# A change to a kernel

A Trainium2 kernel in raw Bass. Each change is traced through the code before it is run; then its result is given, and at the end why.

## The inputs

From the reference program:

~~~python
D_MODEL = 1024
BATCH = 1
SEQ = 512
DEPTH = 1
DEC_BATCH = 1
DEC_SEQ = 64
PAST_LEN = 1024
CHUNK = 64
N_Q_HEADS = 8
N_KV_HEADS = 2
GQA = N_Q_HEADS // N_KV_HEADS
HEAD_DIM = 64
WINDOW = 128
WINDOW_BLOCKS = WINDOW // CHUNK
BAND = (WINDOW_BLOCKS + 1) * CHUNK
ATT_CACHE = min(WINDOW, PAST_LEN)
ROPE_DIM = HEAD_DIM // 4
ROPE_THETA = 500000.0
ATT_WIDTH = N_Q_HEADS * HEAD_DIM
KV_WIDTH = N_KV_HEADS * HEAD_DIM
SSM_GROUP = 16
SSM_WIDTH = D_MODEL // 2
N_SSM_GROUPS = SSM_WIDTH // SSM_GROUP
SSM_STATE = 64
MIX_WIDTH = ATT_WIDTH + SSM_WIDTH
IN_WIDTH = ATT_WIDTH + 2 * KV_WIDTH + SSM_WIDTH
N_MEM = 256
CA_HEADS = 4
CA_HEAD_DIM = 128
CA_WIDTH = CA_HEADS * CA_HEAD_DIM
N_EXPERT_GROUPS = 4
EXPERTS_PER_GROUP = 8
N_EXPERTS = N_EXPERT_GROUPS * EXPERTS_PER_GROUP
TOP_K = 2
D_EXPERT = 512
MOE_BLOCK = 256
EPS = 1e-6
NEG = -1e30
F32 = jnp.float32
kernel_name = 'hymba_style_streaming_swa_s5_hmoe_step'
~~~

The reference program's inputs, by name, type and shape:

~~~text
x_prompt: float32 [1, 512, 1024]
x_sample: float32 [1, 64, 1024]
cache_attn_k: float32 [1, 1, 128, 2, 64]
cache_attn_v: float32 [1, 1, 128, 2, 64]
state_ssm_re: float32 [1, 1, 32, 64]
state_ssm_im: float32 [1, 1, 32, 64]
cache_mem_k: float32 [1, 1, 256, 4, 128]
cache_mem_v: float32 [1, 1, 256, 4, 128]
mem_prompt: float32 [1, 256, 1024]
norm_mix: float32 [1, 1024]
w_in: float32 [1, 1024, 1280]
q_norm: float32 [1, 64]
k_norm: float32 [1, 64]
attn_sink: float32 [1, 8]
ssm_lambda_re: float32 [1, 32, 64]
ssm_lambda_im: float32 [1, 32, 64]
ssm_log_dt: float32 [1, 32]
ssm_b_re: float32 [1, 32, 64, 16]
ssm_b_im: float32 [1, 32, 64, 16]
ssm_c_re: float32 [1, 32, 16, 64]
ssm_c_im: float32 [1, 32, 16, 64]
ssm_d: float32 [1, 32, 16]
ssm_w_glu: float32 [1, 32, 16, 16]
ssm_b_glu: float32 [1, 32, 16]
norm_attn_out: float32 [1, 512]
norm_ssm_out: float32 [1, 512]
w_out: float32 [1, 1024, 1024]
norm_cross: float32 [1, 1024]
norm_mem: float32 [1, 1024]
w_cq: float32 [1, 1024, 512]
w_ck: float32 [1, 1024, 512]
w_cv: float32 [1, 1024, 512]
cq_norm: float32 [1, 128]
ck_norm: float32 [1, 128]
w_co: float32 [1, 512, 1024]
norm_ffn: float32 [1, 1024]
w_router_group: float32 [1, 1024, 4]
b_router_group: float32 [1, 4]
w_router_expert: float32 [1, 1024, 32]
b_router_expert: float32 [1, 32]
w_e_gate: float32 [1, 32, 1024, 512]
w_e_up: float32 [1, 32, 1024, 512]
w_e_down: float32 [1, 32, 512, 1024]
~~~

## The kernel

This version passes the check below. Parts that the changes do not touch are left out, as marked.

~~~python
import math
import numpy as np
DM, SEQ, DEC, PAST = 1024, 512, 64, 1024
NTOK = SEQ + DEC
P = 128
T = 5
HD, NQ, NKV = 64, 8, 2
ROPE = 16
NG, SG, SN = 32, 16, 64
NPAIR = NG // 2
L = 8
NCH_P, NCH_S = SEQ // L, DEC // L
NCH = NCH_P + NCH_S
# ... lines 14 to 20 left out
ROWS = [P, P, P, P, DEC]
TOK0 = [0, 128, 256, 384, 512]
# ... lines 23 to 31 stand in the diff
       'ssm_d', 'ssm_w_glu', 'ssm_b_glu', 'norm_attn_out', 'norm_ssm_out', 'w_out', 'norm_cross',
       'norm_mem', 'w_cq', 'w_ck', 'w_cv', 'cq_norm', 'ck_norm', 'w_co', 'norm_ffn', 'w_router_group',
       'b_router_group', 'w_router_expert', 'b_router_expert', 'w_e_gate', 'w_e_up', 'w_e_down']
OUTS = [('y_prompt', (1, SEQ, DM)), ('y_sample', (1, DEC, DM)),
# ... lines 36 to 38 left out
        ('attn_k_sample', (1, 1, DEC, 2, 64)), ('attn_v_sample', (1, 1, DEC, 2, 64)),
        ('ssm_re_sample', (1, 1, NG, SN)), ('ssm_im_sample', (1, 1, NG, SN))]
def constants():
    ident = np.eye(P, dtype=np.float32)
    tri = np.triu(np.ones((P, P), np.float32), 1)
    inv = 500000.0 ** (-np.arange(0, ROPE, 2, dtype=np.float32) / ROPE)
    rope = np.zeros((P, T, 2, 16), np.float32)
    for t in range(T):
        pos = (TOK0[t] + np.arange(P)) if t < 4 else (PAST + np.arange(P))
        ang = (pos.astype(np.float32)[:, None] * inv[None, :].astype(np.float32)).astype(np.float32)
        c, s = np.cos(ang), np.sin(ang)
        rope[:, t, 0] = np.concatenate([c, c], 1)
        rope[:, t, 1] = np.concatenate([-s, s], 1)
    mask = np.zeros((P, P + 2 * P), np.float32)
    for b in (0, 64):
        mask[b, 0:64] = 1.0
        mask[b + 1, 64:128] = 1.0
        mask[b, P + 192:P + 256] = -1e30
        mask[b + 1, P:P + 64] = -1e30
    row = np.concatenate([np.arange(4, 0, -1), np.arange(8, 0, -1), 64 * np.arange(1, 9),
                          64 * np.arange(NEXP), 64 * (31 - np.arange(NEXP)), np.arange(N_OVF)])
    row = np.broadcast_to(row.astype(np.float32)[None], (P, row.size))
    return {'c_ident': ident, 'c_tri': tri, 'c_rope': rope.reshape(P, -1), 'c_mask': mask,
            'c_row': np.ascontiguousarray(row)}
CONSTS = constants()
def build(nc, A):
# ... lines 65 to 70 left out
    with ExitStack() as ctx:
# ... lines 72 to 89 left out
        xT = view(wide, 0, 8, NTOK)
# ... lines 91 to 93 left out
        w_in = view(slot[0], 0, 8, 1280)
        usb = view(slot[0], 10240, 512)
# ... lines 96 to 99 left out
        uc = view(slot[0], 0, 8, 512)
        yc = uc
        ucg = view(slot[0], 6400, NG, P)
# ... lines 103 to 113 left out
        w_cq = view(slot[0], 4096, 8, 512)
        w_co = view(slot[0], 8192, 4, DM)
        WB = view(slot[1], 0, 2, NPAIR, P)
        GLU = view(slot[1], 0, NG, P)
        Wt = view(slot[1], 4096, 2, NPAIR, P)
        M = view(slot[1], 8192, NG, P)
# ... lines 120 to 148 left out
        x1T = view(wide, 0, 8, P)
        qc = view(wide, 1024, 512)
# ... lines 151 to 153 left out
        oT = view(wide, 4096, 4, P)
# ... lines 155 to 174 left out
        gqk = sb("gqk", [P, 2, 64])
        gcol = sb("gcol", [P, 42])
        sinkr = sb("sinkr", [P, 2, 8])
        tiny = sb("tiny", [P, 192])
        ssm_s = sb("ssm_s", [P, 24, NPAIR])
# ... lines 180 to 186 left out
        mixT = xT
        g_mix, g_cross, g_mem = gcol[:, 0:8], gcol[:, 8:16], gcol[:, 16:24]
        g_ao, g_so, g_cq = gcol[:, 24:28], gcol[:, 28:32], gcol[:, 32:33]
        g_ffn = gcol[:, 34:42]
        bank = [ctx.enter_context(nc.psum_tensor(f"bank{b}", [P, 512], F32)) for b in range(8)]
# ... lines 192 to 202 left out
        S = {n: sem(n) for n in names}
        block = ctx.enter_context(nc.Block())
        @block.sync
        def _(sp):
# ... lines 207 to 220 left out
            for t in range(T):
                r = ROWS[t]
                sp.wait_ge(S['u_sent'], t + 1)
# ... lines 224 to 229 left out
            sp.wait_ge(S['proj_ps'], T)
            ld(uc[0:NCH, :, :], u_dram.rearrange("(c s) n -> c s n", s=L), 'uc_ld')
            sp.wait_ge(S['qk_ready'], 5)
# ... lines 233 to 239 stand in the diff
                       Kt[32 * r:32 * r + 16, :, :, 0:P - s * SG].rearrange("p g a n -> p (g a) n"), 'm_ready')
            sp.wait_ge(S['b_ps'], 6)
            ld(w_out_a[:, :, :], A['w_out'][0, 0:512, :].rearrange("(p k) n -> p k n", k=4), 'ld_wout')
            sp.wait_ge(S['cleared'], 1)
            for h in range(4):
                cols = slice(256 * h, 256 * h + 256)
                ld(slots_in[0:24 * P, cols].rearrange("(b p) n -> p b n", p=P),
                   zero[:, :].unsqueeze(1).to_broadcast([P, 24, 256]), 'zero_done')
# ... lines 248 to 332 left out
        def _(pool):
# ... lines 334 to 356 left out
            e = lambda z: z.unsqueeze(3).to_broadcast(shp)
            f = lambda z: z.unsqueeze(2).to_broadcast(shp)
            V4 = [V[:, i].rearrange("p a (n m) -> p a n m", m=SG) for i in range(2)]
            t4 = pooltmp.rearrange("p (a n m) -> p a n m", a=NPAIR, n=9)
            tt(t4, e(powj[:, 1]), f(CT[:, 1]), ALU.mult)
            tt(V4[0], e(powj[:, 0]), f(CT[:, 0]), ALU.mult)
            tt(V4[0], V4[0], t4, ALU.add)
            tt(t4, e(powj[:, 1]), f(CT[:, 0]), ALU.mult)
# ... lines 365 to 370 stand in the diff
            link(pool.tensor_copy(ES, SN_))
            def square():
# ... lines 373 to 395 left out
            for i in range(2):
# ... lines 397 to 404 stand in the diff
                ld(GLU[s * SG:s * SG + SG, :, s * SG:s * SG + SG],
                   A['ssm_w_glu'][0].rearrange("g p q -> p g q"), 'ld_glu')
# ... lines 407 to 423 left out
            for c in range(2):
                pool.indirect_dma_start(
                    out=slots_in, out_offset=bass.IndirectOffsetOnAxis(ap=idx[0:DEC, 5 * c + 4:5 * c + 5], axis=0),
                    in_=h3[4][0:DEC, :], in_offset=None).then_inc(S['sc_done0'], 16)
            pool.wait_ge(S['sc_done0'], 64)
            pool.wait_ge(S['sc_done1'], 96)
            def load_x(b, j, waited):
                if waited is not None:
                    pool.wait_ge(S['xgt_ps'], waited)
                    pool.nop()
                pool.dma_start(xg[j][0:CAP, :], slots_in[bass.ds(b * CAP, CAP), :]).then_inc(S[f'xg_ld{j}'], 16)
# ... lines 435 to 440 left out
            load_x(0, 0, None)
# ... lines 442 to 451 stand in the diff
            pool.wait_ge(S['y_out1'], 32 * 16)
# ... lines 453 to 469 left out
        def _(pe):
            def tr(out, in_, n, s=None):
                i = pe.transpose(out, in_, ident[0:n, 0:n])
                if s:
                    i.then_inc(S[s], 1)
                return i
# ... lines 476 to 483 left out
            def c_transposes(a):
# ... lines 485 to 487 left out
                else:
                    pe.wait_ge(S['c_sb'], 1)
# ... lines 490 to 492 left out
            def x_transposes(t):
                r = ROWS[t]
                pe.wait_ge(S[f'ld_x{t}'], 16)
                xv = x[:, t, :].rearrange("p (q k) -> p k q", k=8)
                for h in range(2):
                    if t:
                        pe.wait_ge(S['xt_sb'], 2 * (t - 1) + h + 1)
                    for k in range(4):
                        m = tr(bank[h][:, r * k:r * k + r], xv[0:r, 4 * h + k, :], r)
                    m.then_inc(S['xt_ps'], 1)
            def project(t):
                r = ROWS[t]
# ... lines 505 to 518 stand in the diff
                    pe.wait_ge(S['qk_ready'], n + 1)
                    if n:
                        pe.wait_ge(S['qkt_sb'], n)
                    for i in range(4):
                        tr(bank[5][:, P * i:P * i + r], qk[0:r, P * i:P * i + P], r)
                else:
                    r = P
# ... lines 526 to 544 stand in the diff
                    if g2 == 0:
                        pe.wait_ge(S['wt_sb'], 8)
                    else:
                        pe.wait_ge(S['k_sb'], 1)
                    rows = slice(64 * g2, 64 * g2 + 64)
                    for pr in range(NPAIR):
                        a, r = divmod(pr, 4)
                        out = bank[7][32 * r:32 * r + 16, P * a:P * a + P]
                        pe.matmul(out, Bb[rows, 0, pr, :], V[rows, 0, pr, 0:P], start=True, stop=False)
                        m = pe.matmul(out, Bb[rows, 1, pr, :], V[rows, 1, pr, 0:P], start=False, stop=True)
                    m.then_inc(S['k_ps'], 1)
            def ssm_bank(u):
# ... lines 557 to 563 stand in the diff
                        pe.wait_ge(S['u_sb'], u - 1)
                    for o in range(lo, hi):
                        g = 2 * (o % 16) + o // 16
                        m = tr(ssm_bank(u)[:, (o - lo) * NCH:(o - lo + 1) * NCH],
                               ucg[0:NCH, g, :], NCH)
                    m.then_inc(S['u_ps'], 1)
            def b_matmuls():
                pe.wait_ge(S['u_sb'], 6)
                for u, (lo, hi) in enumerate(UNITS):
                    if u >= 2:
                        pe.wait_ge(S['b_sb'], u - 1)
                    for o in range(lo, hi):
                        a, pr = divmod(o, NPAIR)
# ... lines 577 to 582 left out
            def y_matmuls():
# ... lines 584 to 586 left out
                for u, (lo, hi) in enumerate(UNITS):
                    if u >= 2:
                        pe.wait_ge(S['y_sb'], u - 1)
                    for o in range(lo, hi):
                        g2, pr = divmod(o, NPAIR)
# ... lines 592 to 626 left out
            def my_transposes():
                for u in range(8):
# ... lines 629 to 634 left out
                    for i in range(4):
                        m = tr(ssm_bank(u)[:, NCH * i:NCH * i + NCH], yc[0:NCH, 4 * th + i, P * k:P * k + P], NCH)
                    m.then_inc(S['my_ps'], 1)
# ... lines 638 to 645 stand in the diff
                    par, kv = divmod(b, 2)
                    rows = slice(64 * par, 64 * par + 64)
                    if i:
                        pe.wait_ge(S['pt_sb'], 4 * (i - 1) + b + 1)
                    if i < 4:
                        for s in range(2):
                            pe.matmul(bank[b][:, 256 * s:256 * s + w], maskb[rows, 0:P],
                                      maskb[rows, P + 256 - w:P + 256], start=s == 0, stop=False, skip_group_check=True)
                    for s in range(2):
                        m = pe.matmul(bank[b][0:r, 256 * s:256 * s + w], qT[rows, 2 * kv + s, TOK0[i]:TOK0[i] + r],
                                      kT[rows, kv, k0:k0 + w], start=i == 4 and s == 0, stop=s == 1,
                                      skip_group_check=True)
                m.then_inc(S['s_ps'], 1)
# ... lines 659 to 682 left out
            def att_transposes(i):
# ... lines 684 to 686 left out
                for k in range(4):
                    m = tr(bank[5][:, r * k:r * k + r], av[0:r, k, :], r)
                m.then_inc(S['at_ps'], 1)
            def out_attention(t):
                r = ROWS[t]
                if t == 0:
                    pe.wait_ge(S['ld_wout'], 16)
# ... lines 694 to 700 stand in the diff
                r = ROWS[t]
# ... lines 702 to 705 left out
                if t >= 2:
# ... lines 707 to 713 stand in the diff
                if a == 0:
# ... lines 715 to 717 left out
                for h in range(2):
                    for k in range(4):
                        m = tr(bank[2 * a + h][:, P * k:P * k + P], mxv[:, 4 * h + k, :], P)
# ... lines 721 to 743 left out
            def cross_q(t):
# ... lines 745 to 750 left out
                for h in range(2):
                    for k in range(4):
                        m = tr(bank[h][:, r * k:r * k + r], xv[0:r, 4 * h + k, :], r)
                    m.then_inc(S['xt_ps'], 1)
                pe.wait_ge(S['ld_wcq'], 16)
# ... lines 756 to 762 stand in the diff
                pe.wait_ge(S['cqn'], t + 1)
# ... lines 764 to 766 left out
                for h in range(CAH):
                    m = tr(bank[3][:, P * h:P * h + r], qc[0:r, P * h:P * h + P], r)
# ... lines 769 to 775 left out
            def cross_out(t):
# ... lines 777 to 794 left out
                pe.wait_ge(S['co_sb'], t + 1)
# ... lines 796 to 802 stand in the diff
                r = ROWS[t]
# ... lines 804 to 807 left out
                for h in range(2):
                    for k in range(4):
                        m = tr(bank[2 + h][:, r * k:r * k + r], xv[0:r, 4 * h + k, :], r)
# ... lines 811 to 817 left out
            def counts():
                pe.wait_ge(S['oh_ready'], 1)
# ... lines 820 to 848 stand in the diff
            att_transposes(0)
            out_attention(0)
            att_out(1)
            scores(2)
# ... lines 853 to 966 left out
        def _(act):
            def cp(out, in_, s, **kw):
                return act.activation(out, in_, ACT.Identity if kw else ACT.Copy, **kw).then_inc(S[s], 1)
# ... lines 970 to 979 left out
            for a, n in ((0, 'ssm_c_re'), (1, 'ssm_c_im')):
                for d in range(2):
# ... lines 982 to 999 stand in the diff
                act.wait_ge(S['rms'], 1)
# ... lines 1001 to 1007 stand in the diff
                if t == 4:
                    act.wait_ge(S['kout'], 32)
                act.activation(qk[0:r, 0:512], bank[2][0:r, :], ACT.Identity, scale=rt_)
                act.activation(qk[0:r, 512:640], bank[3][0:r, 0:128], ACT.Identity, scale=rt_).then_inc(S['proj_sb'], 1)
            def qkt_evac(n):
                act.wait_ge(S['qk_ps'], n + 1)
                if n < 5:
                    r = ROWS[n]
                    act.activation(qT[:, :, TOK0[n]:TOK0[n] + r],
                                   bank[5][:, :].rearrange("p (a b) -> p a b", a=4)[:, :, 0:r], ACT.Copy)
                    kc = KCOL[n]
# ... lines 1019 to 1039 stand in the diff
                for r in range(4):
# ... lines 1041 to 1055 stand in the diff
                    act.activation(dst[:, lo * NCH:hi * NCH], bank[6 + u % 2][:, 0:(hi - lo) * NCH], ACT.Copy).then_inc(S[s], 1)
            def att_exp(i):
# ... lines 1058 to 1066 left out
            def pt_evac(i):
# ... lines 1068 to 1070 left out
                for b in range(4):
# ... lines 1072 to 1075 left out
                    if i == 4:
                        act.activation(PT[:, 4 * b:4 * b + 4:2, 0:r], ps[:, 0:4:2, 0:r], ACT.Copy)
                        act.activation(PT[0:64, 4 * b + 1:4 * b + 4:2, 0:r], ps[0:64, 1:4:2, 0:r], ACT.Copy
                                       ).then_inc(S['pt_sb'], 1)
                    elif i == 0:
                        act.activation(PT[:, 4 * b:4 * b + 4:2, 0:r], ps[:, 0:4:2, 0:r], ACT.Copy).then_inc(S['pt_sb'], 1)
                    else:
                        act.activation(PT[:, 4 * b:4 * b + 4, :], ps, ACT.Copy).then_inc(S['pt_sb'], 1)
            def att_squares(i):
# ... lines 1085 to 1093 stand in the diff
            att_exp(1)
            pt_evac(1)
# ... lines 1096 to 1103 left out
            act.activation(finrow[0:16, :], bank[6][0:16, :], ACT.Copy).then_inc(S['fin_sb'], 1)
            act.wait_ge(S['z_sb'], 6)
            act.activation(Z, Z, ACT.Tanh, scale=0.5).then_inc(S['ssm_act'], 1)
# ... lines 1107 to 1128 left out
            for u in range(8):
# ... lines 1130 to 1132 left out
                act.activation(dst, bank[6 + u % 2][:, 0:4 * NCH].rearrange("p (t c) -> p c t", t=4), ACT.Identity,
                               scale=g_so[:, k:k + 1]).then_inc(S['my_sb'], 1)
            act.wait_ge(S['rms'], 2)
            for a in range(2):
                act.wait_ge(S['mk_ps'], a + 1)
                act.activation(mkt[a], bank[4 + a][:, :], ACT.Identity, scale=tiny[:, 68 + a:69 + a]).then_inc(S['mk_sb'], 1)
# ... lines 1139 to 1144 left out
            def mkT_evac(n):
# ... lines 1146 to 1148 left out
                act.activation(mkT[:, :, P * n:P * n + P], bank[4 + n % 2][:, :].rearrange("p (a b) -> p a b", a=4),
                               ACT.Copy).then_inc(S['mkT_sb'], 1)
# ... lines 1151 to 1156 left out
            for a in range(2):
                act.wait_ge(S['mv_ps'], a + 1)
                act.activation(mv[:, a, :], bank[6 + a][:, :], ACT.Identity, scale=tiny[:, 68 + a:69 + a]).then_inc(S['mv_sb'], 1)
            mkT_evac(2)
            mkT_evac(3)
            def cross_q(t):
                r = ROWS[t]
# ... lines 1164 to 1170 stand in the diff
                act.activation(qcT[:, :, 0:r], bank[3][:, :].rearrange("p (a b) -> p a b", a=4)[:, :, 0:r], ACT.Identity,
                               scale=gcol[:, 33:34]).then_inc(S['cqT_sb'], 1)
# ... lines 1173 to 1211 left out
            act.wait_ge(S['rms'], 4)
            for t in range(4):
                act.activation(h3[t], x[:, t, :], ACT.Identity, scale=tiny[:, 85 + t:86 + t]).then_inc(S['h3a'], 1)
            act.wait_ge(S['asked'], 2)
            act.activation(rt[:, RT_EG:RT_EG + 20], rt[:, RT_EG:RT_EG + 20], ACT.Exp).then_inc(S['answered'], 1)
            act.wait_ge(S['asked'], 3)
            act.activation(rt[:, RT_D:RT_D + 5], rt[:, RT_D:RT_D + 5], ACT.Exp).then_inc(S['answered'], 1)
            def expert(jj, b):
                act.wait_ge(S['xgt_ps'], b + 1)
                act.activation(xgT[jj].rearrange("p a b -> p (a b)"), bank[jj][:, :], ACT.Copy).then_inc(S['xgt_sb'], 1)
# ... lines 1222 to 1224 left out
                act.activation(act1, bank[2 + jj][:, 0:256], ACT.Tanh, scale=0.5).then_inc(S['silu'], 1)
# ... lines 1226 to 1228 left out
                act.activation(hT.rearrange("p a b -> p (a b)"), bank[4][:, 0:256], ACT.Copy).then_inc(S['ht_sb'], 1)
            act.wait_ge(S['slots_ready'], 1)
            act.wait_ge(S['sc_done0'], 32)
            act.activation(h3[4][0:DEC, :], x[0:DEC, 4, :], ACT.Identity, scale=tiny[0:DEC, 89:90]).then_inc(S['h3a'], 1)
# ... lines 1233 to 1241 left out
            with act.Fori(0, N_OVF - 1) as k:
                with act.If(novf > k + 1):
                    act.wait_ge(S['xgt_ps'], k + 34)
                    act.activation(xgT[0].rearrange("p a b -> p (a b)"), bank[0][:, :], ACT.Copy).then_inc(S['xgt_sb'], 1)
                    act.wait_ge(S['gu_used'], k + 34)
                    act.wait_ge(S['hact_ready'], k + 33)
                    act.activation(act1, bank[2][:, 0:256], ACT.Tanh, scale=0.5).then_inc(S['silu'], 1)
                    act.wait_ge(S['ht_ps'], k + 34)
                    act.wait_ge(S['dn_used'], k + 33)
                    act.activation(hT.rearrange("p a b -> p (a b)"), bank[4][:, 0:256], ACT.Copy).then_inc(S['ht_sb'], 1)
# ... lines 1252 to 1263 left out
        def _(v):
# ... lines 1265 to 1275 left out
            def rsqrt(out, in_, scale, rows, n, s=None):
                a, y, t_ = rs_v[0:rows, 0:n], rs_y[0:rows, 0:n], rs_t[0:rows, 0:n]
                ts(a, in_, scale, EPS, ALU.mult, ALU.add)
                ts(y.bitcast(I32), a.bitcast(I32), -0.5, 1597463007.0, ALU.mult, ALU.add)
                for i in range(3):
                    stt(t_, y, -0.5, y, ALU.mult, ALU.mult)
                    tt(t_, t_, a, ALU.mult)
                    if i < 2 or s is None:
# ... lines 1284 to 1293 stand in the diff
            link(v.tensor_copy(smrow[0:32, 768:896].rearrange("p (a b) -> p a b", a=8),
# ... lines 1295 to 1300 stand in the diff
            v.tensor_copy(g_so, bank[7][:, 192:196]).then_inc(S['sm'], 1)
            def constants():
                v.wait_ge(S['ld_const'], 16 * 12)
                link(v.tensor_copy(trib[:, 0:P], trif))
                v.memset(trib[:, P:2 * P], 1.0)
                link(v.tensor_copy(maskb[:, :], maskf[:, :]))
                ts(gqk[:, 0, :], gqk[:, 0, :], HD ** -0.5, None, ALU.mult)
                ts(gcol[:, 33:34], gcol[:, 32:33], CAD ** -0.5, None, ALU.mult)
                link(v.tensor_copy(sinkr[:, 1, :].rearrange("p (a b) -> p a b", a=2),
                                   sinkr[:, 0, :].rearrange("p (b a) -> p a b", a=2)))
                v.nop().then_inc(S['cst'], 1)
# ... lines 1312 to 1315 left out
            def ssm_scalars():
# ... lines 1317 to 1335 left out
                v.tensor_scalar(COSA, W2, -1.0, math.pi / 2, ALU.mult, ALU.add).then_inc(S['asked'], 1)
# ... lines 1337 to 1350 left out
                v.wait_ge(S['answered'], 1)
# ... lines 1352 to 1384 left out
                v.wait_ge(S['c_sb'], 2)
# ... lines 1386 to 1399 left out
            def c_evac(a):
# ... lines 1401 to 1404 left out
                v.tensor_scalar(CT[64:128, a], ps[64:128, :, 1, :], f_, None, ALU.mult).then_inc(S['c_sb'], 1)
            def ssm_wb():
                shp = [P, NPAIR, L, SG]
                e = lambda z: z.unsqueeze(3).to_broadcast(shp)
                f = lambda z: z.unsqueeze(2).to_broadcast(shp)
                o4 = [WB[:, i].rearrange("p a (n m) -> p a n m", m=SG) for i in range(2)]
                t4 = wbtmp.rearrange("p (a n m) -> p a n m", a=NPAIR, n=L)
                tt(t4, e(powr[:, 1]), f(Bb[:, 1]), ALU.mult)
                tt(o4[0], e(powr[:, 0]), f(Bb[:, 0]), ALU.mult)
                tt(o4[0], o4[0], t4, ALU.subtract)
# ... lines 1415 to 1430 stand in the diff
                tt(sq[0:r, :], qk[0:r, :], qk[0:r, :], ALU.mult)
                link(v.tensor_reduce(tiny[0:r, 90:100], sq[0:r, :].rearrange("p (a b) -> p a b", a=10), AX.X, ALU.add))
                rsqrt(tiny[0:r, 100:110], tiny[0:r, 90:100], 1.0 / HD, r, 10)
                q3 = qk[0:r, :].rearrange("p (a b) -> p a b", a=10)
                s3 = sq[0:r, :].rearrange("p (a b) -> p a b", a=10)
                tt(s3, q3, tiny[0:r, 100:110].unsqueeze(2).to_broadcast([r, 10, HD]), ALU.mult)
                v.tensor_tensor(q3[:, 0:8], s3[:, 0:8], gqk[0:r, 0:1, :].to_broadcast([r, 8, HD]), ALU.mult)
                tt(q3[:, 8:10], s3[:, 8:10], gqk[0:r, 1:2, :].to_broadcast([r, 2, HD]), ALU.mult)
                cc = rope[0:r, t, 0:1, :].to_broadcast([r, 10, 16])
                s_lo = rope[0:r, t, 1:2, 0:8].to_broadcast([r, 10, 8])
                s_hi = rope[0:r, t, 1:2, 8:16].to_broadcast([r, 10, 8])
# ... lines 1442 to 1444 left out
                tt(s3[:, :, 0:16], q3[:, :, 0:16], cc, ALU.mult)
# ... lines 1446 to 1461 stand in the diff
            qk_norm(1)
            xt_evac(4)
            qk_norm(2)
            qk_norm(3)
            qk_norm(4)
            v.wait_ge(S['uc_ld'], 16)
            v.tensor_copy(ucg[0:NCH].rearrange("p (g b) (s q) -> p b g s q", b=2, q=SG)[:, 0],
                          uc[0:NCH].rearrange("p s (g b q) -> p b g s q", b=2, q=SG)[:, 0]).then_inc(S['ucg'], 1)
            Br, Bi = Bst[:, 0], Bst[:, 1]
            fl = lambda z: z.rearrange("p a b -> p (a b)")
            Tc, Ts, Brf, Bif = fl(Trot[:, 0]), fl(Trot[:, 1]), fl(Br), fl(Bi)
# ... lines 1473 to 1479 stand in the diff
                    tt(W2, mi, b_, ALU.mult)
# ... lines 1481 to 1513 left out
            def z_add():
                bv = Db[:, 1, :].rearrange("p (a g) -> p g a", g=2)
                for u, (lo, hi) in enumerate(UNITS):
# ... lines 1517 to 1519 left out
                    v.tensor_tensor(Z[:, lo * NCH:hi * NCH].rearrange("p (a c) -> p a c", a=n),
                                    bank[6 + u % 2][:, 0:n * NCH].rearrange("p (a c) -> p a c", a=n),
                                    bv[:, g2, a0:a0 + n].unsqueeze(2).to_broadcast([P, n, NCH]), ALU.add).then_inc(S['z_sb'], 1)
# ... lines 1523 to 1565 left out
            def att_T(i):
                r = ROWS[i]
                v.wait_ge(S['at_ps'], i + 1)
                v.tensor_tensor(mixT[:, 0:4, TOK0[i]:TOK0[i] + r],
                                bank[5][:, 0:4 * r].rearrange("p (a b) -> p a b", a=4),
                                g_ao.unsqueeze(2).to_broadcast([P, 4, r]), ALU.mult).then_inc(S['at_sb'], 1)
            def x1_add(n):
                half, t = divmod(n, T)
                b = 4 if half == 0 else 2 * (t % 2)
                r = ROWS[t]
# ... lines 1576 to 1582 stand in the diff
            att_denominator(0)
# ... lines 1584 to 1628 left out
            def mk_norm(a):
# ... lines 1630 to 1638 left out
                v.tensor_tensor(mk3, ms3, gck[:, :].unsqueeze(1).to_broadcast([P, CAH, CAD]), ALU.mult).then_inc(S['mkn'], 1)
# ... lines 1640 to 1646 left out
            def cross_x(t):
                r = ROWS[t]
                for h in range(2):
                    v.wait_ge(S['xt_ps'], 2 * (T + t) + h + 1)
                    v.tensor_tensor(x1T[:, 4 * h:4 * h + 4, 0:r], bank[h][:, 0:4 * r].rearrange("p (a b) -> p a b", a=4),
                                    g_cross[:, 4 * h:4 * h + 4].unsqueeze(2).to_broadcast([P, 4, r]), ALU.mult
                                    ).then_inc(S['xt_sb'], 1)
            def cross_q(t):
                r = ROWS[t]
                v.wait_ge(S['cq_sb'], t + 1)
# ... lines 1657 to 1671 left out
            def cross_p(t):
# ... lines 1673 to 1675 left out
                v.tensor_tensor(cP[0:r], cP[0:r], tiny[0:r, 176:180].unsqueeze(2).to_broadcast([r, CAH, 256]), ALU.mult
                                ).then_inc(S['cpn'], 1)
            def x2_add(t):
                r = ROWS[t]
# ... lines 1680 to 1686 stand in the diff
            for t in range(T):
# ... lines 1688 to 1694 left out
            def route():
# ... lines 1696 to 1723 left out
                v.tensor_tensor(eg, lg, bc(gm.unsqueeze(2), T, 4), ALU.subtract).then_inc(S['asked'], 1)
                v.wait_ge(S['answered'], 2)
# ... lines 1726 to 1736 left out
                v.tensor_tensor(d, m2, m1, ALU.subtract).then_inc(S['asked'], 1)
                v.wait_ge(S['answered'], 3)
# ... lines 1739 to 1792 left out
            v.wait_ge(S['rms'], 4)
# ... lines 1794 to 1851 left out
~~~

## The check

Each version is built for the chip and then run in the instruction-level simulator with its race detector on. The run must end, and the outputs must be finite and agree with the reference within bounds. A version can fail by a data race, a semaphore race, a deadlock, NaN or inf, wrong values, a read of memory that it has not written, or a refusal by the build. The simulator fills memory that was never written with NaN and refuses most reads of bytes that still belong to an earlier tile. The race detector takes semaphore waits and drains, with what follows from them, as order. Queue order serves between TensorE's matmuls and transposes, except in the row-tile case below; on another engine it does not order a compute instruction's write after an earlier compute instruction's read, whatever the distance. It also counts as data races, when nothing orders them, two engines on one PSUM bank and 32-partition quadrant, reads included; two matmuls from different row tiles of one tiling mode into one bank and quadrant; and two Pool instructions in which different Q7 cores both read or both write the same 16 partitions, the cores being counted from each operand's start partition. A wait on an engine's compute instruction covers its earlier compute instructions. Most reads of SBUF or PSUM bytes last written under another tensor's name are refused, padding included.

## Change 1, to the kernel above

~~~diff
--- before.py
+++ after.py
@@ -23,9 +23,12 @@
 KCOL = [0, 128, 256, 384, 640]
 VIDX = [0, 1, 2, 3, 5]
 PHYS = [1, 2, 0]
+UROWS = [slice(0, P)] * 4 + [slice(DEC, P)]
 UNITS = [(0, 7), (7, 14), (14, 16), (16, 23), (23, 30), (30, 32)]
 MAGIC = 12582912.0
 RT_EG, RT_D, RT_G1, RT_G2 = 185, 470, 480, 485
+def half_rows(t, h):
+    return slice(0, P) if t < 4 else slice(DEC * h, DEC * h + DEC)
 INS = ['x_prompt', 'x_sample', 'cache_attn_k', 'cache_attn_v', 'state_ssm_re', 'state_ssm_im',
        'cache_mem_k', 'cache_mem_v', 'mem_prompt', 'norm_mix', 'w_in', 'q_norm', 'k_norm', 'attn_sink',
        'ssm_lambda_re', 'ssm_lambda_im', 'ssm_log_dt', 'ssm_b_re', 'ssm_b_im', 'ssm_c_re', 'ssm_c_im',
@@ -233,7 +236,7 @@
             ld(A['attn_k_sample'][0, 0].rearrange("s h d -> s (h d)"), qk[0:DEC, 512:640], 'kout')
             ld(A['attn_v_sample'][0, 0].rearrange("s h d -> s (h d)"), vt[0:DEC, 5, :], 'kout')
             sp.wait_ge(S['k_sb'], 2)
-            sp.wait_ge(S['ssm_made'], 3)
+            sp.wait_ge(S['ssm_made'], 2)
             for s in range(L):
                 for r in range(4):
                     ld(M[s * SG:s * SG + SG, 8 * r:8 * r + 8, s * SG:P],
@@ -365,6 +368,9 @@
             tt(V4[1], e(powj[:, 0]), f(CT[:, 1]), ALU.mult)
             pool.tensor_tensor(V4[1], V4[1], t4, ALU.subtract).then_inc(S['ssm_made'], 1)
             pool.wait_ge(S['ssm_made'], 1)
+            pool.wait_ge(S['wb_ready'], 1)
+            pool.wait_ge(S['cst'], 1)
+            pool.memset(M.rearrange("p a b -> p (a b)"), 0.0).then_inc(S['ssm_made'], 1)
             q = lambda i: ssm_s[:, i, :]
             SN_, CS_, RHO8, EC, ES, E1, E2 = q(8), q(9), q(15), q(16), q(17), q(22), q(23)
             link(pool.tensor_copy(EC, CS_))
@@ -397,8 +403,6 @@
                 link(pool.tensor_copy(Trot[:, i, :, NCH_P:NCH], Trot[:, i, :, 0:NCH_S]))
             link(pool.tensor_copy(R8[:, :, :], RHO8.unsqueeze(2).to_broadcast([P, NPAIR, NCH])))
             pool.memset(R8[:, :, 0:NCH:NCH_P], 0.0).then_inc(S['ssm_made'], 1)
-            pool.wait_ge(S['wb_ready'], 1)
-            pool.memset(M.rearrange("p a b -> p (a b)"), 0.0).then_inc(S['ssm_made'], 1)
             pool.wait_ge(S['wt_ps'], 8)
             link(pool.memset(GLU.rearrange("p a b -> p (a b)"), 0.0))
             for s in range(L):
@@ -442,10 +446,10 @@
             load_x(1, 1, None)
             with pool.Fori(0, 15) as it:
                 for j in range(2):
+                    load_x(it * 2 + (j + 2), j, it * 2 + (j + 1))
                     store_y(it * 2 + j, j, it * 2 + (j + 1))
-                    load_x(it * 2 + (j + 2), j, it * 2 + (j + 1))
+            load_x(32, 0, 31)
             store_y(30, 0, 31)
-            load_x(32, 0, 31)
             store_y(31, 1, 32)
             store_y(32, 0, 33)
             pool.wait_ge(S['y_out0'], 32 * 17)
@@ -505,14 +509,21 @@
                 pe.wait_ge(S['xt_sb'], 2 * t + 2)
                 if t:
                     pe.wait_ge(S['proj_sb'], t)
+                u_rows = UROWS[t]
                 for k in range(8):
                     if t == 0 and k % 4 == 0:
                         pe.wait_ge(S[f'ld_win{k // 4}'], 32)
                     lhs = xT[:, k, TOK0[t]:TOK0[t] + r]
+                    pe.matmul(bank[3][0:r, 0:256], lhs, w_in[:, k, 512:768], start=k == 0, stop=k == 7)
                     pe.matmul(bank[2][0:r, :], lhs, w_in[:, k, 0:512], start=k == 0, stop=k == 7)
-                    pe.matmul(bank[3][0:r, 0:256], lhs, w_in[:, k, 512:768], start=k == 0, stop=k == 7)
-                    m = pe.matmul(bank[4][0:r, :], lhs, w_in[:, k, 768:1280], start=k == 0, stop=k == 7)
-                m.then_inc(S['proj_ps'], 1)
+                    m = pe.matmul(bank[4][u_rows, :], lhs, w_in[:, k, 768:1280], start=k == 0, stop=k == 7)
+                    if t in (3, 4):
+                        if k == 7:
+                            m.then_inc(S['proj_ps'], 1)
+                        if k % 2:
+                            w_transposes(4 * (t - 3) + k // 2)
+                if t < 3:
+                    m.then_inc(S['proj_ps'], 1)
             def qk_transposes(n):
                 if n < 5:
                     r = ROWS[n]
@@ -526,19 +537,19 @@
                     pe.wait_ge(S['ld_cache'], 32)
                     pe.wait_ge(S['qkt_sb'], n)
                 for i in range(2):
-                    m = tr(bank[6][:, P * i:P * i + r],
+                    m = tr(bank[6 if n < 5 else 5][:, P * i:P * i + r],
                            kdup[0:r, 2 * i:2 * i + 2, :].rearrange("p d n -> p (d n)"), r)
                 m.then_inc(S['qk_ps'], 1)
-            def w_transposes():
-                pe.wait_ge(S['wb_ready'], 1)
-                pe.wait_ge(S['c_sb'], 2)
-                for u in range(8):
-                    if u:
-                        pe.wait_ge(S['wt_sb'], u)
-                    for i in range(4):
-                        a, pr = divmod(4 * u + i, NPAIR)
-                        m = tr(bank[7][:, P * i:P * i + P], WB[:, a, pr, :], P)
-                    m.then_inc(S['wt_ps'], 1)
+            def w_transposes(u):
+                if u == 0:
+                    pe.wait_ge(S['wb_ready'], 1)
+                    pe.wait_ge(S['c_sb'], 2)
+                else:
+                    pe.wait_ge(S['wt_sb'], u)
+                for i in range(4):
+                    a, pr = divmod(4 * u + i, NPAIR)
+                    m = tr(bank[7][:, P * i:P * i + P], WB[:, a, pr, :], P)
+                m.then_inc(S['wt_ps'], 1)
             def k_matmuls():
                 pe.wait_ge(S['ssm_made'], 1)
                 for g2 in range(2):
@@ -557,7 +568,7 @@
                 return bank[6 + u % 2]
             def u_transposes():
                 pe.wait_ge(S['ucg'], 2)
-                pe.wait_ge(S['qkt_sb'], 6)
+                pe.wait_ge(S['qkt_sb'], 5)
                 pe.wait_ge(S['k_sb'], 2)
                 for u, (lo, hi) in enumerate(UNITS):
                     if u >= 2:
@@ -638,8 +649,10 @@
             def scores(i):
                 r = ROWS[i]
                 if i == 0:
+                    pe.wait_ge(S['qkt_sb'], 4)
+                    pe.wait_ge(S['cst'], 1)
+                if i == 4:
                     pe.wait_ge(S['qkt_sb'], 6)
-                    pe.wait_ge(S['cst'], 1)
                     pe.wait_ge(S['ld_const'], 16 * 12)
                 k0, w = (0, P) if i == 0 else (512, 192) if i == 4 else ((i - 1) * P, 2 * P)
                 for b in range(4):
@@ -694,7 +707,7 @@
                 pe.wait_ge(S['at_sb'], t + 1)
                 for k in range(4):
                     for h in range(2):
-                        m = pe.matmul(bank[4 + h][0:r, :], mixT[:, k, TOK0[t]:TOK0[t] + r],
+                        m = pe.matmul(bank[4 + h][half_rows(t, h), :], mixT[:, k, TOK0[t]:TOK0[t] + r],
                                       w_out_a[:, k, 512 * h:512 * h + 512], start=k == 0, stop=k == 3)
                 m.then_inc(S['wo_ps'], 1)
             def out_ssm(t):
@@ -707,7 +720,7 @@
                     pe.wait_ge(S['x1'], T + t - 1)
                 for k in range(4):
                     for h in range(2):
-                        m = pe.matmul(bank[2 * (t % 2) + h][0:r, :], mixT[:, 4 + k, TOK0[t]:TOK0[t] + r],
+                        m = pe.matmul(bank[2 * (t % 2) + h][half_rows(t, h), :], mixT[:, 4 + k, TOK0[t]:TOK0[t] + r],
                                       w_out_s[:, k, 512 * h:512 * h + 512], start=k == 0, stop=k == 3)
                 m.then_inc(S['wo_ps'], 1)
             def mem_transposes(a):
@@ -756,7 +769,12 @@
                 for k in range(8):
                     if k % 4 == 0:
                         pe.wait_ge(S['xt_sb'], 2 * (T + t) + k // 4 + 1)
-                    m = pe.matmul(bank[2][0:r, :], x1T[:, k, 0:r], w_cq[:, k, :], start=k == 0, stop=k == 7)
+                    if t < 4:
+                        m = pe.matmul(bank[2][0:r, :], x1T[:, k, 0:r], w_cq[:, k, :], start=k == 0, stop=k == 7)
+                    else:
+                        for h in range(2):
+                            m = pe.matmul(bank[2][half_rows(t, h), 0:256], x1T[:, k, 0:r], w_cq[:, k, 256 * h:256 * h + 256],
+                                          start=k == 0, stop=k == 7)
                 m.then_inc(S['cq_ps'], 1)
             def cross_scores(t):
                 r = ROWS[t]
@@ -796,7 +814,7 @@
                 pe.wait_ge(S['ld_wco'], 16)
                 for k in range(4):
                     for h in range(2):
-                        m = pe.matmul(bank[h][0:r, :], oT[:, k, 0:r], w_co[:, k, 512 * h:512 * h + 512],
+                        m = pe.matmul(bank[h][half_rows(t, h), :], oT[:, k, 0:r], w_co[:, k, 512 * h:512 * h + 512],
                                       start=k == 0, stop=k == 3)
                 m.then_inc(S['cw_ps'], 1)
             def router(t):
@@ -820,29 +838,28 @@
                 hot = hotb
                 pe.matmul(bank[5][:, 0:160], trib[:, 0:P], hot, start=True, stop=True)
                 pe.matmul(bank[6][:, 0:160], trib[:, P:2 * P], hot, start=True, stop=True).then_inc(S['cnt_ps'], 1)
+            x_transposes(0)
+            project(0)
             small()
-            x_transposes(0)
+            x_transposes(1)
             c_transposes(0)
             c_transposes(1)
-            x_transposes(1)
-            project(0)
+            project(1)
             x_transposes(2)
-            project(1)
             qk_transposes(0)
+            project(2)
             x_transposes(3)
-            project(2)
             qk_transposes(1)
-            w_transposes()
+            project(3)
             x_transposes(4)
-            project(3)
             qk_transposes(2)
             project(4)
             qk_transposes(3)
             k_matmuls()
+            scores(0)
             qk_transposes(4)
+            u_transposes()
             qk_transposes(5)
-            scores(0)
-            u_transposes()
             b_matmuls()
             att_out(0)
             scores(1)
@@ -982,18 +999,17 @@
                     ld(Craw[:, a, :, d, :], A[n][0].rearrange("(a g) q n -> (g q) a n", a=4), 'ld_c')
             for a, n in ((0, 'ssm_b_re'), (1, 'ssm_b_im')):
                 ld(Braw[:, a, :, :], A[n][0].rearrange("(a b) n p -> (b n) a p", b=2), 'ld_b')
-            act.wait_ge(S['asked'], 1)
-            act.activation(ssm_s[:, 8:10, :], ssm_s[:, 6:8, :], ACT.Sin).then_inc(S['answered'], 1)
             def squares(t):
                 r = ROWS[t]
                 act.wait_ge(S[f'ld_x{t}'], 16)
                 if t:
                     act.wait_ge(S['ssx'], t)
                 act.activation(x_sq[0:r, :], x[0:r, t, :], ACT.Square, accum_out=tiny[0:r, t:t + 1]).then_inc(S['ssx'], 1)
+            act.wait_ge(S['cleared'], 1)
             for t in range(T):
-                if t == 0:
-                    act.wait_ge(S['cleared'], 1)
                 squares(t)
+            act.wait_ge(S['asked'], 1)
+            act.activation(ssm_s[:, 8:10, :], ssm_s[:, 6:8, :], ACT.Sin).then_inc(S['answered'], 1)
             def proj_evac(t):
                 r = ROWS[t]
                 act.wait_ge(S['proj_ps'], t + 1)
@@ -1001,7 +1017,7 @@
                 if t:
                     act.wait_ge(S['u_stored'], 16 * t)
                 rt_ = tiny[0:r, 8 + t:9 + t]
-                act.activation(usb[0:r, :], bank[4][0:r, :], ACT.Identity, scale=rt_).then_inc(S['u_sent'], 1)
+                act.activation(usb[0:r, :], bank[4][UROWS[t], :], ACT.Identity, scale=rt_).then_inc(S['u_sent'], 1)
                 act.activation(vt[0:r, VIDX[t], :], bank[3][0:r, 128:256], ACT.Identity, scale=rt_)
                 if t:
                     act.wait_ge(S['qk_ps'], t)
@@ -1019,21 +1035,25 @@
                 else:
                     r, kc = P, 512
                 act.activation(kT[:, :, kc:kc + r],
-                               bank[6][:, 0:256].rearrange("p (a b) -> p a b", a=2)[:, :, 0:r], ACT.Copy).then_inc(S['qkt_sb'], 1)
-            def wt_evac():
-                for u in range(8):
+                               bank[6 if n < 5 else 5][:, 0:256].rearrange("p (a b) -> p a b", a=2)[:, :, 0:r], ACT.Copy).then_inc(S['qkt_sb'], 1)
+            def wt_evac(units):
+                for u in units:
                     act.wait_ge(S['wt_ps'], u + 1)
-                    act.activation(Wt[:, u // 4, 4 * (u % 4):4 * (u % 4) + 4, :].rearrange("p a b -> p (a b)"),
-                                   bank[7][:, :], ACT.Copy).then_inc(S['wt_sb'], 1)
+                    a, pr = divmod(4 * u, NPAIR)
+                    act.activation(Wt[:, a, pr:pr + 4, :].rearrange("p a b -> p (a b)"), bank[7][:, :], ACT.Copy
+                                   ).then_inc(S['wt_sb'], 1)
             proj_evac(0)
             proj_evac(1)
             qkt_evac(0)
             proj_evac(2)
             qkt_evac(1)
-            wt_evac()
+            wt_evac(range(3))
             proj_evac(3)
+            wt_evac(range(3, 4))
             qkt_evac(2)
+            wt_evac(range(4, 7))
             proj_evac(4)
+            wt_evac(range(7, 8))
             qkt_evac(3)
             for g2 in range(2):
                 act.wait_ge(S['k_ps'], g2 + 1)
@@ -1041,15 +1061,14 @@
                     m = act.activation(Kt[32 * r:32 * r + 16, g2, :, :].rearrange("p a n -> p (a n)"),
                                        bank[7][32 * r:32 * r + 16, :], ACT.Copy)
                 m.then_inc(S['k_sb'], 1)
+            act.wait_ge(S['uc_ld'], 16)
+            uview = uc[0:NCH].rearrange("p s (g b q) -> p b g s q", b=2, q=SG)
+            gview = ucg[0:NCH].rearrange("p (g b) (s q) -> p b g s q", b=2, q=SG)
+            act.activation(gview[:, 1], uview[:, 1], ACT.Copy).then_inc(S['ucg'], 1)
             qkt_evac(4)
             for d in range(2):
                 act.dma_start(kdup.rearrange("p (a d) n -> p a d n", d=2)[:, :, d, :], A['cache_attn_k'][0, 0]
                               ).then_inc(S['ld_cache'], 16)
-            act.wait_ge(S['uc_ld'], 16)
-            uview = uc[0:NCH].rearrange("p s (g b q) -> p b g s q", b=2, q=SG)
-            gview = ucg[0:NCH].rearrange("p (g b) (s q) -> p b g s q", b=2, q=SG)
-            act.activation(gview[:, 1], uview[:, 1], ACT.Copy).then_inc(S['ucg'], 1)
-            qkt_evac(5)
             def unit_evac(dst, ps, s):
                 for u, (lo, hi) in enumerate(UNITS):
                     act.wait_ge(S[ps], u + 1)
@@ -1085,9 +1104,10 @@
                 r = ROWS[i]
                 act.wait_ge(S['a_ready'], i + 1)
                 act.activation(a_sq[0:r, :], atile[0:r, :], ACT.Square, accum_out=tiny[0:r, 64:65]).then_inc(S['ssa'], 1)
-            act.wait_ge(S['ssm_made'], 2)
+            act.wait_ge(S['ssm_made'], 3)
             att_exp(0)
             unit_evac(U, 'u_ps', 'u_sb')
+            qkt_evac(5)
             unit_evac(Bst.rearrange("p a b c -> p (a b c)"), 'b_ps', 'b_sb')
             pt_evac(0)
             att_squares(0)
@@ -1164,7 +1184,13 @@
                 act.wait_ge(S['cq_ps'], t + 1)
                 if t == 0:
                     act.wait_ge(S['rms'], 3)
-                act.activation(qc[0:r, :], bank[2][0:r, :], ACT.Identity, scale=tiny[0:r, 185 + t:186 + t]).then_inc(S['cq_sb'], 1)
+                rt_ = tiny[0:r, 185 + t:186 + t]
+                if t < 4:
+                    act.activation(qc[0:r, :], bank[2][0:r, :], ACT.Identity, scale=rt_).then_inc(S['cq_sb'], 1)
+                else:
+                    act.activation(qc[0:r, 0:256], bank[2][half_rows(t, 0), 0:256], ACT.Identity, scale=rt_)
+                    act.activation(qc[0:r, 256:512], bank[2][half_rows(t, 1), 0:256], ACT.Identity, scale=rt_
+                                   ).then_inc(S['cq_sb'], 1)
             def cross_qT(t):
                 r = ROWS[t]
                 act.wait_ge(S['cqT_ps'], t + 1)
@@ -1284,10 +1310,21 @@
                         stt(out if i == 2 else y, t_, 1.5, y, ALU.add, ALU.mult)
                     else:
                         v.scalar_tensor_tensor(out, t_, 1.5, y, ALU.add, ALU.mult).then_inc(S[s], 1)
+            def xt_evac(t):
+                r = ROWS[t]
+                for h in range(2):
+                    v.wait_ge(S['xt_ps'], 2 * t + h + 1)
+                    if t == 0 and h == 0:
+                        v.wait_ge(S['ld_gain'], 16)
+                    v.tensor_tensor(xT[:, 4 * h:4 * h + 4, TOK0[t]:TOK0[t] + r],
+                                    bank[h][:, 0:4 * r].rearrange("p (a b) -> p a b", a=4),
+                                    g_mix[:, 4 * h:4 * h + 4].unsqueeze(2).to_broadcast([P, 4, r]), ALU.mult
+                                    ).then_inc(S['xt_sb'], 1)
             v.memset(tiny[:, :], 1.0).then_inc(S['dve_step'], 1)
             step[0] += 1
             v.wait_ge(S['dve_step'], step[0])
             v.memset(zero[:, :], 0.0).then_inc(S['cleared'], 1)
+            xt_evac(0)
             v.wait_ge(S['ld_ssm'], 16 * 8)
             v.tensor_copy(smrow[0:16, 256:384].rearrange("p (a b) -> p a b", a=2),
                           smrow[0:16, 1024:1026].unsqueeze(2).to_broadcast([16, 2, 64]))
@@ -1295,6 +1332,8 @@
                                smrow[0:32, 1026:1042].unsqueeze(1).to_broadcast([32, 8, 16])))
             v.tensor_copy(smrow[0:32, 896:1024].rearrange("p (a b) -> p a b", a=8),
                           smrow[0:32, 1042:1058].unsqueeze(1).to_broadcast([32, 8, 16])).then_inc(S['sm'], 1)
+            v.wait_ge(S['ssx'], T)
+            rsqrt(tiny[:, 8:13], tiny[:, 0:5], 1.0 / DM, P, 5, 'rms')
             v.wait_ge(S['sm_ps'], 1)
             link(v.tensor_copy(ssm_s[:, 0:5, :].rearrange("p a b -> p (a b)"), bank[7][:, 0:80]))
             link(v.tensor_copy(Db[:, :, :].rearrange("p a b -> p (a b)"), bank[7][:, 128:192]))
@@ -1415,16 +1454,6 @@
                 tt(t4, e(powr[:, 1]), f(Bb[:, 0]), ALU.mult)
                 tt(o4[1], e(powr[:, 0]), f(Bb[:, 1]), ALU.mult)
                 v.tensor_tensor(o4[1], o4[1], t4, ALU.add).then_inc(S['wb_ready'], 1)
-            def xt_evac(t):
-                r = ROWS[t]
-                for h in range(2):
-                    v.wait_ge(S['xt_ps'], 2 * t + h + 1)
-                    if t == 0 and h == 0:
-                        v.wait_ge(S['ld_gain'], 16)
-                    v.tensor_tensor(xT[:, 4 * h:4 * h + 4, TOK0[t]:TOK0[t] + r],
-                                    bank[h][:, 0:4 * r].rearrange("p (a b) -> p a b", a=4),
-                                    g_mix[:, 4 * h:4 * h + 4].unsqueeze(2).to_broadcast([P, 4, r]), ALU.mult
-                                    ).then_inc(S['xt_sb'], 1)
             def qk_norm(t):
                 r = ROWS[t]
                 v.wait_ge(S['proj_sb'], t + 1)
@@ -1446,16 +1475,13 @@
                 tt(q3[:, :, 0:16], s3[:, :, 0:16], tb, ALU.add)
                 v.tensor_copy(kdup[0:r, :, :].rearrange("p (a d) n -> p a d n", d=2),
                               q3[:, 8:10, :].unsqueeze(2).to_broadcast([r, 2, 2, HD])).then_inc(S['qk_ready'], 1)
-            xt_evac(0)
+            xt_evac(1)
             c_evac(0)
             c_evac(1)
             ssm_scalars()
-            xt_evac(1)
             ssm_b()
-            v.wait_ge(S['ssx'], T)
-            rsqrt(tiny[:, 8:13], tiny[:, 0:5], 1.0 / DM, P, 5, 'rms')
+            xt_evac(2)
             constants()
-            xt_evac(2)
             ssm_wb()
             qk_norm(0)
             xt_evac(3)
@@ -1473,7 +1499,7 @@
             X1, X2 = rot[:, 0].rearrange("p (a b) -> p a b", a=NPAIR), rot[:, 1].rearrange("p (a b) -> p a b", a=NPAIR)
             def scan_in():
                 v.wait_ge(S['b_sb'], 6)
-                v.wait_ge(S['ssm_made'], 2)
+                v.wait_ge(S['ssm_made'], 3)
                 mr, mi = powj[:, 0, :, 8], powj[:, 1, :, 8]
                 for dst, a_, b_, op in ((Br, H0R, H0I, ALU.subtract), (Bi, H0I, H0R, ALU.add)):
                     tt(W1, mr, a_, ALU.mult)
@@ -1576,7 +1602,7 @@
                 v.wait_ge(S['wo_ps'], n + 1)
                 for h in range(2):
                     m = v.tensor_tensor(x[0:r, t, 512 * h:512 * h + 512], x[0:r, t, 512 * h:512 * h + 512],
-                                        bank[b + h][0:r, :], ALU.add)
+                                        bank[b + h][half_rows(t, h), :], ALU.add)
                 m.then_inc(S['x1'], 1)
             att_max(0)
             scan_in()
@@ -1680,7 +1706,7 @@
                 v.wait_ge(S['cw_ps'], t + 1)
                 for h in range(2):
                     m = v.tensor_tensor(x[0:r, t, 512 * h:512 * h + 512], x[0:r, t, 512 * h:512 * h + 512],
-                                        bank[h][0:r, :], ALU.add)
+                                        bank[h][half_rows(t, h), :], ALU.add)
                 m.then_inc(S['x2'], 1)
             cross_x(0)
             cross_q(0)
~~~

### Trace

1. Hunks in order.
- Constants: `UROWS`, `half_rows`.
- SP: M load waits `ssm_made` 2 (was 3).
- Pool: memset of M moves ahead of the Trot/R8 work, with waits on `wb_ready` and `cst`; it is now increment 2 and R8 is 3.
- Pool: `load_x` before `store_y` in the expert loop.
- PE `project`: bank 3 before bank 2, bank 4 at rows 64:128 for t=4, `w_transposes(u)` interleaved at t=3,4.
- PE: cache K transposes move from bank 6 to bank 5; `u_transposes` waits `qkt_sb` 5; `scores(0)` waits 4 and `scores(4)` waits 6.
- PE: `out_attention`, `out_ssm`, `cross_q`, `cross_out` split t=4 over partition halves; new call order.
- ACT: squares before Sin, `usb` from rows 64:128, split `wt_evac`, ucg copy earlier, `qkt_evac(5)` after the U evacuation, `ssm_made` 3, split qc.
- DVE: `xt_evac(0)` and the rms rsqrt earlier, order 0,1,c,2; `scan_in` waits `ssm_made` 3; `x1_add` and `x2_add` read halves.

2. `ssm_made`. Pool alone is printed incrementing it: V4 gives 1, M memset 2, R8 memset 3. SP writes M after `sp.wait_ge(S['ssm_made'], 2)`, so the zeros precede the loads. `scan_in` and ACT used 2 for R8 and now use 3. `k_matmuls` keeps 1 for V. Each consumer follows the renumbering. M is floats 8192..12287 of slot 1, apart from WB (0..4095) and Wt (4096..8191). The wait on `wb_ready` covers DVE's `wbtmp` use and the wait on `cst` covers the constants staging. Where `pooltmp` lies, and whether the left-out Trot lines use it, is not printed.

3. Can the earlier Pool waits close a cycle? `cst` and `wb_ready` come from DVE `constants()` and `ssm_wb()`, whose only printed wait is on the `ld_const` loads. `constants()` follows `xt_evac(2)`, needing `x_transposes(2)`, which follows `project(1)`, needing `proj_sb` 1. That comes from `proj_evac(0)`, after Sin, which needs `asked` 1 from `ssm_scalars()`, earlier on DVE. No cycle.

4. Start of the kernel. PE does `x_transposes(0)`; `xt_evac(0)` gives `xt_sb` 2; `project(0)` runs; then `small()` needs `sm` 1. DVE meanwhile reaches `v.wait_ge(S['ssx'], T)`, fed by ACT squares that need only `cleared` and x. Then `sm_ps`. All are satisfiable. The wait on the load of `ident` is not printed (lines 476 to 483), and neither is where `x_sq` lies; no verdict can rest on them.
The earlier rsqrt's last operation carries `rms` rather than a step link. Does a later rsqrt overwrite `rs_t` unordered with that read? The next `link(v.tensor_copy(ssm_s...` comes after it on DVE, and its wait covers earlier instructions. Closed.

5. Early PSUM. `small()` uses bank 7 (the DVE evacuations read `bank[7]`). `project(0)` uses 2, 3, 4 and x transposes use 0, 1. `w_transposes(0)` waits `c_sb` 2, consistent with C transposes in bank 7; their bank is not printed. `project(1)` waits `proj_sb` 1, the last ACT instruction of `proj_evac(0)`, which covers banks 4, 3 and 2.

6. The interleave by hand.
- project(3): xt_sb 8, proj_sb 3. k=1 runs u=0. k=3 runs u=1, waiting wt_sb 1. k=5 runs u=2, waiting 2. k=7 increments proj_ps to 4, then u=3 waits wt_sb 3.
- ACT before that: proj_evac(2) needs qk_ps 2, from `qk_transposes(1)`, issued ahead of project(3). Then qkt_evac(1) and `wt_evac(range(3))` give wt_sb 3, so u=3 runs.
- `proj_evac(3)` waits proj_ps 4 and qk_ps 3. PE passes u=3, does `x_transposes(4)` and `qk_transposes(2)`, which need qk_ready 3 from qk_norm(2), needing proj_sb 3. That is met.
- wt_evac(3) gives wt_sb 4. project(4) needs proj_sb 4 and xt_sb 10. u=4..6 are served by `wt_evac(range(4, 7))`, and u=7 waits 7. proj_evac(4) then needs proj_ps 5 and qk_ps 4 from `qk_transposes(3)`, issued after project(4) with qk_ready 4. wt_evac(7) gives 8.
`proj_ps` rises once per t. The transposes write bank 7 only, so the open groups in banks 2 to 4 are untouched. The new `a, pr = divmod(4 * u, NPAIR)` equals `u // 4, 4 * (u % 4)`.

7. Bank 4 at t=4: M=64 output at partitions 64:128 is a column tile at 64, with K=128, so there are no different row tiles. `start` at k=0 clears quadrants 2 and 3, exactly those written. ACT reads `bank[4][UROWS[t], :]` into `usb[0:64]` with scale `tiny[0:64]`; 64 partitions start at 64. The Trainium skill does not state a rule tying an ACT input's start partition to its output or pointer. Legal on what is known.

8. `scores(0)` now precedes `qk_transposes(4)` and overwrites banks 2 and 3. Is proj_evac(4), which reads both, done? It waits `qkt_sb` 4, from qkt_evac(3), and the ACT list places `proj_evac(4)` before it. A wait on an engine's compute instruction covers its earlier compute instructions, so banks 2 and 3 are free. Banks 0 and 1 were released by xt_sb 10 in project(4). qT and kT for tile 0 are written; maskb is covered by `cst`. Scores 1 to 3 read kT columns 0:512, all from qkt_sb 4. `scores(4)` reads 512:704 and waits 6.

9. Cache keys in bank 5. `qk_transposes(5)` waits qkt_sb 5, so qkt_evac(4) has read bank 5. kdup is refilled by ACT's DMA only after qkt_evac(4), which waited qk_ps 5. U transposes take bank 6 after qkt_sb 5 and bank 7 after k_sb 2. ACT evacuates U first, then qkt_evac(5); PE issues them in that order. b_matmuls waits u_sb 6. No cycle. Later bank 5 writes come in att_transposes(0); its waits are left out, but ACT's `att_squares(0)` follows qkt_evac(5).

10. ucg on ACT: `uc_ld` follows SP's `proj_ps` T, so w_in is dead; ACT has already sent u for t=4, so SP is not held by it. ucg (6400..10495) overlaps usb (10240 on). The uc load reads what the u stores wrote, and DVE's half takes the same `uc_ld`; the SP line ordering stores before it is left out.

11. Split outputs. t=4 out_attention: bank 4 rows 0:64, bank 5 rows 64:128; `x1_add` reads `bank[b + h][half_rows(t, h), :]` with b=4. The SSM half uses banks 0 and 1 on both sides. cross_out and `x2_add` match on banks 0 and 1. DVE has one SBUF and one PSUM tensor input, so the two-SBUF-inputs quadrant hazard does not arise.

12. cross_q t=4 keeps two groups open in bank 2, columns 0:256, rows 0:64 and 64:128. Does the second `start` clear the first's bits? By the Trainium skill's PSUM page the zero region is bank × written quadrants, and groups in different quadrants are independent. Different column tiles with K=128 share a bank legally. ACT reads both halves and puts `cq_sb` on the second, covering the first. A coarser group check cannot be excluded.

13. Expert loop: load(2) waits xgt_ps 1, store(0), load(3) waits 2, store(1); last, load(32) waits 31 and then stores 30, 31, 32. A load waits only for the transpose of the block it replaces, and the store ahead of it is already issued. `xg_ld0` increments stay one at a time, because block 30 was consumed before xgt_ps 31. Closed.

14. No fault follows from the printed lines. The riskiest new access is `scores(0)` writing banks 2 and 3, closed by `pe.wait_ge(S['qkt_sb'], 4)` with `proj_evac(4)` ahead on ACT. The residue is the unseen `ident` wait and `x_sq` and `pooltmp` placement (a race or wrong values), and a group check on cross_q. The forecast is a pass.

Verdict before the run: it passes the check (chance of passing: 73 in 100).

### Result

The version passed the check.

## Why change 1 passed

A near version failed with a data race:

~~~text
RaceCondition: Single-core race (core 0)
READ(gqk) without proper synchronization with prior op WRITE(gqk) that updates ld_const to 32, but this READ only waited on ld_const >= 0. The prior op is SDMA packets on SWDGE queue 0 (qPoolDynamic) engines 0,1,2,3,4,5,6,7,8,9,10,11,12,13,14,15 (#1 on engine 0).
Prior Instruction I-300 :  PL DMACopy out=[dt.float32@gqk_set:[[128, 128], [1, 64]]] in=[dt.float32@in_q_norm_set:[[0, 128], [1, 64]]] queue=qPoolDynamic mode=Copy oob_is_err=True cce_op=AluOpType.bypass single_packet=False ant_dge_precooked=False  update:S[ld_const]+=16
[cut]
~~~

From that version to this one (the hunks that bear on the fault; 6 others are left out):

~~~diff
--- before.py
+++ after.py
@@ -1482,9 +1482,9 @@
             ssm_b()
             xt_evac(2)
+            constants()
             ssm_wb()
             qk_norm(0)
             xt_evac(3)
             qk_norm(1)
-            constants()
             xt_evac(4)
             qk_norm(2)
~~~

A place that breaks easily is the DVE call order. `qk_norm(t)` multiplies by `gqk[0:r, 0:1, :]`, and its only printed wait before that is `proj_sb`, which does not cover the gain loads. The protection lies in another function. `constants()` begins with `v.wait_ge(S['ld_const'], 16 * 12)`, that is 192, and scales `gqk[:, 0, :]` by `HD ** -0.5`.

In this version the order is `xt_evac(2)`, `constants()`, `ssm_wb()`, `qk_norm(0)`, so the load wait and the scaling precede every use of `gqk` in `qk_norm`.

The near version called `constants()` after `qk_norm(1)`. Its message reports a READ of `gqk` that "only waited on ld_const >= 0" against the DMA of `in_q_norm` into it, which brings `ld_const` to 32. The reader is not named; likely it is the multiply in `qk_norm(0)`. The message gives the rule: a read must be ordered after the DMA write. The Trainium skill likewise says that the data has landed only at the full completion count.

By the code, `qk_norm(0)` and `qk_norm(1)` there would also use an unscaled query gain (not run). The shown part of the message names `gqk` and `ld_const`; what the left-out hunks change is not printed.

The other risk, `scores(0)` reusing banks 2 and 3, is held by `pe.wait_ge(S['qkt_sb'], 4)`.

The trace in hindsight. The forecast was right. 

Steps 6, 8 and 9 carried the verdict on counts and bank reuse, and their numbers recount correctly. The trace did not test who orders `qk_norm`'s read of `gqk`; step 3 only places `constants()` after `xt_evac(2)`. The near version failed exactly there, so that risk was left open.

Steps 2, 4, 5, 9 and 10 leaned in part on left-out lines: `pooltmp`, `ident` and `x_sq`, the bank of the C transposes, the waits of `att_transposes`, and the order of the u stores. The pass settles these for the simulator, as well as step 12's doubt about a group check on `cross_q`. It settles nothing about the chip.

To carry over. When calls on one engine are reordered, list for each read of a DMA-loaded buffer the wait that covers its load, and check that the function holding that wait still runs before the first reader.
